# A change to a kernel

A Trainium2 kernel in raw Bass. Each change is traced through the code before it is run; then its result is given, and at the end why.

## The inputs

From the reference program:

~~~python
D_MODEL = 1024
BATCH = 1
SEQ = 1024
DEPTH = 1
DEC_BATCH = 8
DEC_SEQ = 8
PAST_LEN = 2048
PAGE_SIZE = 128
HEAD_DIM = 64
H_DIFF = 4
H_SB = 8
DIFF_W = H_DIFF * 2 * HEAD_DIM
SB_W = H_SB * HEAD_DIM
MIX_W = DIFF_W + SB_W
N_BUCKETS = 32
MAX_DISTANCE = 128
N_GROUPS = 4
EXPERTS_PER_GROUP = 4
TOP_K_INNER = 2
D_EXPERT = 256
Q_BLOCK = 128
NORM_EPS = 1e-6
SUBLN_EPS = 1e-5
kernel_name = 'hymba_diffattn_stickbreak_hmoe_step'
_drawn_inputs = setup_inputs
def setup_inputs(seed: int = 0) -> dict:
    key = jax.random.key(seed)
    ks = jax.random.split(key, 24)
    n_pages = PAST_LEN // PAGE_SIZE
    n_pool = (DEC_BATCH * n_pages * 5) // 4
    nrm = lambda k, s, sc: jax.random.normal(k, s, jnp.float32) * sc
    page_table = jax.random.permutation(ks[0], n_pool)[:DEC_BATCH * n_pages].reshape(DEC_BATCH, n_pages).astype(jnp.int32)
    return {
        'x_prompt': nrm(ks[1], (BATCH, SEQ, D_MODEL), 1.0),
        'x_sample': nrm(ks[2], (DEC_BATCH, DEC_SEQ, D_MODEL), 1.0),
        'cache_kv_diff': nrm(ks[3], (n_pool, PAGE_SIZE, DEPTH, 2, H_DIFF, 2 * HEAD_DIM), 1.0),
        'cache_kv_sb': nrm(ks[4], (n_pool, PAGE_SIZE, DEPTH, 2, H_SB, HEAD_DIM), 1.0),
        'page_table': page_table,
        'rel_bias': nrm(ks[5], (N_BUCKETS, H_DIFF), 0.5),
        'g_mix': 1.0 + nrm(ks[6], (DEPTH, D_MODEL), 0.02),
        'w_in': nrm(ks[7], (DEPTH, D_MODEL, 3 * MIX_W), D_MODEL ** -0.5),
        'lambda_q1': nrm(ks[8], (DEPTH, HEAD_DIM), 0.1),
        'lambda_k1': nrm(ks[9], (DEPTH, HEAD_DIM), 0.1),
        'lambda_q2': nrm(ks[10], (DEPTH, HEAD_DIM), 0.1),
        'lambda_k2': nrm(ks[11], (DEPTH, HEAD_DIM), 0.1),
        'subln_g': 1.0 + nrm(ks[12], (DEPTH, 2 * HEAD_DIM), 0.02),
        'w_out': nrm(ks[13], (DEPTH, MIX_W, D_MODEL), MIX_W ** -0.5),
        'g_ffn': 1.0 + nrm(ks[14], (DEPTH, D_MODEL), 0.02),
        'w_group': nrm(ks[15], (DEPTH, D_MODEL, N_GROUPS), D_MODEL ** -0.5),
        'b_group': nrm(ks[16], (DEPTH, N_GROUPS), 0.01),
        'w_erouter': nrm(ks[17], (DEPTH, D_MODEL, N_GROUPS, EXPERTS_PER_GROUP), D_MODEL ** -0.5),
        'b_erouter': nrm(ks[18], (DEPTH, N_GROUPS, EXPERTS_PER_GROUP), 0.01),
        'w_gate': nrm(ks[19], (DEPTH, N_GROUPS, EXPERTS_PER_GROUP, D_MODEL, D_EXPERT), D_MODEL ** -0.5),
        'w_up': nrm(ks[20], (DEPTH, N_GROUPS, EXPERTS_PER_GROUP, D_MODEL, D_EXPERT), D_MODEL ** -0.5),
        'w_down': nrm(ks[21], (DEPTH, N_GROUPS, EXPERTS_PER_GROUP, D_EXPERT, D_MODEL), D_EXPERT ** -0.5),
        'g_final': 1.0 + nrm(ks[22], (D_MODEL,), 0.02),
    }
def setup_inputs(seed=0):
    import zlib
    import numpy as np
    out = dict(_drawn_inputs(seed))
    spreads = {}
    factors = {'lambda_k1': 6.469,
     'lambda_q2': 6.595,
     'subln_g': 10.841,
     'b_group': 19.628,
     'b_erouter': 27.828,
     'g_final': 7.972,
     'g_ffn': 3.515}
    for name, (base, spread) in spreads.items():
        noise = np.random.default_rng([zlib.crc32(name.encode()), seed]).standard_normal(out[name].shape)
        drawn = base * np.exp(spread * noise) if base else spread * noise
        out[name] = __import__('jax').numpy.asarray(drawn.astype(out[name].dtype))
    for name, factor in factors.items():
        out[name] = (out[name] * factor).astype(out[name].dtype)
    return out
~~~

## The kernel

This version passes the check below. Parts that the changes do not touch are left out, as marked.

~~~python
import math
from contextlib import ExitStack
import numpy as np
import concourse.bass as bass
from concourse import mybir
from concourse.alu_op_type import AluOpType as ALU
ACT = mybir.ActivationFunctionType
AX = mybir.AxisListType
F32 = mybir.dt.float32
I32 = mybir.dt.int32
F32R = mybir.dt.float32r
D_MODEL = 1024
# ... lines 13 to 27 left out
P = 128
KC = D_MODEL // P
N_SAMPLE = DEC_BATCH * DEC_SEQ
PT = SEQ // P
TILES = PT + 1
# ... lines 33 to 41 left out
ROW_PLACES = 3
# ... lines 43 to 66 left out
    before, t.held = t.held, ExitStack()
    make(*args)
    before.close()
def clear_left(pool, t):
    for one in t.left:
        pool.sem_clear(one)
# ... lines 73 to 87 left out
def project(nc, t):
    with ExitStack() as ctx:
        sems = []
# ... lines 91 to 94 left out
        def sem(name):
            sems.append(t.held.enter_context(nc.semaphore(name)))
            return sems[-1]
# ... lines 98 to 114 left out
        g_T = sb("g_mix_T", [P, KC])
# ... lines 116 to 128 left out
        g_loaded = sem("g_mix_loaded")
        w_loaded = [sem(f"w_in_loaded{k}") for k in range(KC)]
        hi_done, lo_done = sem("xT_hi_done"), sem("xT_lo_done")
        squares, summed, across_sum = sem("squares_done"), sem("squares_summed_by_lane"), sem("squares_summed_across")
        means, rstd = sem("means_done"), sem("rstd_done")
# ... lines 134 to 141 left out
        w_view = t.w_in.rearrange("(k p) n -> k p n", p=P)
        assert all(t.uses.place[use] == n and use[0] == "keys" for n, use in enumerate(t.uses.order[0:AHEAD_PAGES]))
        tables = Tables(nc, ctx, sems, t, [row_ps[:, n, :] for n in range(2)], by_distance)
# ... lines 145 to 159 left out
        with nc.Block() as block:
            @block.sync
            def _(sp):
                def load_xT(n):
                    if n >= TILES:
                        return
                    if n >= XT_PLACES:
                        sp.wait_ge(lo_done, 2 * (n - XT_PLACES) + 2)
                        sp.wait_ge(squares, n - XT_PLACES + 1)
                    sp.dma_start(x_T[:, n % XT_PLACES, :, :], t.xT[n].rearrange("p (k c) -> p k c", c=P))\
# ... lines 170 to 240 left out
            def _(pool):
                for n in range(TILES):
                    pool.wait_ge(means, n + 1)
                    pool.tensor_tensor(ss[:, 1, n:n + 1], ss[:, 0, n:n + 1], t.neg_half[:, :], ALU.pow).then_inc(rstd, 1)
            @block.tensor
            def _(pe):
# ... lines 247 to 276 left out
                                                 start=(k == 0 and m == 0), stop=(k == KC - 1 and m == 2))
                        else:
                            at = slice(a * P, a * P + P)
                            pairs = ((hT_hi, w_hi), (hT_lo, w_hi), (hT_hi, w_lo)) if a < PT else ((hT_hi, w_hi), (hT_hi, w_lo))
                            for m, (h, w) in enumerate(pairs):
                                last = pe.matmul(pj_ps[:, n % PJ_BANKS, :], h[:, k, at], w[g % 2][:, k, :],
                                                 start=(k == 0 and m == 0), stop=(k == KC - 1 and m == len(pairs) - 1))
                    last.then_inc(pj_done, 1)
                def sum_across(n):
                    pe.wait_ge(summed, n + 1)
                    if n >= 2:
                        pe.wait_ge(means, n - 1)
                    pe.matmul(row_ps[:, n % 2, 0:1], diag[:, n * P:n * P + P], t.ones[:, 0:1], start=True, stop=True)\
                      .then_inc(across_sum, 1)
                def rstd_across(c):
                    c0, c1 = CHUNKS[c]
                    if c == 0:
                        pe.wait_ge(diag_done, TILES)
                    pe.matmul(row_ps[:, c % 2, 0:c1 - c0], t.ones[:, :], diag[:, c0:c1], start=True, stop=True)\
                      .then_inc(across, 1)
                for step in steps:
                    g, n, _ = step
                    product(step)
                    if g == 0 and n:
                        for tile in range(2) if n == 1 else (n,):
                            sum_across(tile)
                    for one in turned_after(step):
                        turn_k(one)
                    if number[step] >= last_of(0):
                        after = number[step] - last_of(0)
                        if after < len(CHUNKS):
                            rstd_across(after)
                        elif after < len(CHUNKS) + H_DIFF + 1:
                            tables.bias(pe, after - len(CHUNKS), row_kept)
# ... lines 311 to 317 stand in the diff
                    at, cols = slice(4 * half, 4 * half + 4), slice(n * P, n * P + live(n))
                    low = hT_lo[:, at, cols] if n < PT else hT_hi[:, at, PT * P + N_SAMPLE:PT * P + 2 * N_SAMPLE]
                    dve.tensor_tensor(low, x_T[:, n % XT_PLACES, at, 0:live(n)], hT_hi[:, at, cols].bitcast(F32),
                                      ALU.subtract).then_inc(lo_done, 1)
                def low_w(g, k):
                    dve.wait_ge(w_hi_done, g * KC + k + 1)
                    dve.scalar_tensor_tensor(w_lo[g % 2][:, k, :], w_raw[:, k, :], g_T[:, k:k + 1],
                                             w_hi[g % 2][:, k, :].bitcast(F32), ALU.mult, ALU.subtract)\
                       .then_inc(w_lo_done, 1)
                def keep_turned(step):
                    n, m = turned[step], staged[step]
                    dve.wait_ge(tr_done, n + 1)
                    if m >= 3:
                        dve.wait_ge(qkT_stored[m % 3], 16 * (m // 3))
                    scale, cols = HEAD ** -0.5 if GROUPS[step[0]][1] == "q" else 1.0, 4 * live(step[1])
                    dve.tensor_scalar_mul(qkT[:, m % 3, 0:cols], tr_ps[:, n % 3, 0:cols], scale).then_inc(tr_kept, 1)
                def fold_rows(step):
                    n, r = number[step], in_rows[step]
                    high, low = slice(0, N_SAMPLE), slice(N_SAMPLE, 2 * N_SAMPLE)
                    dve.wait_ge(pj_done, n + 1)
                    if step[0] == 0:
                        dve.wait_ge(rstd, PT + 1)
                    dve.tensor_scalar_mul(low_rows[step[0] > 0], pj_ps[low, n % PJ_BANKS, :], ss[low, 1, PT:PT + 1]).then_inc(low_taken, 1)
                    row_free(dve, r)
                    dve.wait_ge(rows_kept, r)
                    dve.wait_ge(low_taken, folded.index(step) + 1)
                    dve.scalar_tensor_tensor(proj[high, r % 3, :], pj_ps[high, n % PJ_BANKS, :], ss[high, 1, PT:PT + 1], low_rows[step[0] > 0],
                                             ALU.mult, ALU.add).then_inc(rows_kept, 1)
                def keep_columns(step):
                    n, m = number[step], staged[step]
                    c0, c1 = CHUNKS[step[2]]
                    dve.wait_ge(pj_done, n + 1)
                    dve.wait_ge(row_kept, len(CHUNKS))
                    if m >= 3:
                        dve.wait_ge(qkT_stored[m % 3], 16 * (m // 3))
                    dve.tensor_tensor(qkT[:, m % 3, 0:c1 - c0], pj_ps[:, n % PJ_BANKS, 0:c1 - c0], rstd_row[:, c0:c1],
                                      ALU.mult).then_inc(cols_kept, 1)
                def sum_squares(n):
                    dve.wait_ge(squares, n + 1)
                    dve.tensor_reduce(diag[:, n * P:n * P + P], rstd_row[:, 0:D_MODEL].rearrange("p (k c) -> p c k", c=P),
                                      axis=AX.X, op=ALU.add).then_inc(summed, 1)
                def mean_square(n):
                    dve.wait_ge(across_sum, n + 1)
                    dve.tensor_scalar(ss[:, 0, n:n + 1], row_ps[:, n % 2, 0:1], 1.0 / D_MODEL, NORM_EPS, ALU.mult, ALU.add)\
# ... lines 362 to 367 stand in the diff
                        low_x(k - 2)
                sum_squares(0)
                sum_squares(1)
                for step in steps:
                    g, n, _ = step
                    at = number[step] - number[of_group[g][0]]
                    if g == 0 and n >= 2:
                        mean_square(n)
                    if g == 0 and n + 2 < TILES:
                        low_x(2 * n + 4)
                        low_x(2 * n + 5)
                        sum_squares(n + 2)
                    for one in turned_after(step):
                        keep_turned(one)
                    if step == steps[0]:
                        mean_square(0)
                        mean_square(1)
                    if step in in_cols:
                        keep_columns(step)
                    if step in folded:
                        fold_rows(step)
                    if at < KC and g + 1 < len(GROUPS):
                        low_w(g + 1, at)
                    if step == of_group[0][-1]:
                        tables.widen(dve)
                    after = number[step] - last_of(0) - len(CHUNKS)
                    if 0 <= after < H_DIFF + 1:
                        tables.keep(dve, after)
                    if g == 2 and at == 1:
# ... lines 397 to 404 stand in the diff
                    act.activation(hT_hi[:, 4 * half:4 * half + 4, n * P:n * P + live(n)],
                                   x_T[:, n % XT_PLACES, 4 * half:4 * half + 4, 0:live(n)], ACT.Copy).then_inc(hi_done, 1)
                def square(n):
                    if n:
                        act.wait_ge(summed, n)
                    act.activation(rstd_row[:, 0:D_MODEL], x_T[:, n % XT_PLACES, :, :].rearrange("p k c -> p (k c)"),
                                   ACT.Square).then_inc(squares, 1)
                def high_w(g, k):
                    act.wait_ge(w_loaded[k], 16 * (g + 1))
                    if g >= 2 and k == 0:
                        act.wait_ge(pj_done, last_of(g - 2))
                    act.activation(w_hi[g % 2][:, k, :], w_raw[:, k, :], ACT.Copy, scale=g_T[:, k:k + 1])\
                       .then_inc(w_hi_done, 1)
                def keep_rows(step):
                    n, r = number[step], in_rows[step]
                    tile = step[1]
                    act.wait_ge(pj_done, n + 1)
                    if step[0] == 0:
                        act.wait_ge(rstd, tile + 1)
                    row_free(act, r)
                    if r and by_row[r - 1] in folded:
                        act.wait_ge(rows_kept, r)
                    act.activation(proj[:, r % 3, :], pj_ps[:, n % PJ_BANKS, :], ACT.Copy, scale=ss[:, 1, tile:tile + 1])\
                       .then_inc(rows_kept, 1)
                def diagonal(n):
                    act.activation(diag[:, n * P:n * P + P], t.ident[:, :], ACT.Copy, scale=ss[:, 1, n:n + 1])\
                       .then_inc(diag_done, 1)
                def keep_across(c):
                    c0, c1 = CHUNKS[c]
                    act.wait_ge(across, c + 1)
# ... lines 435 to 443 stand in the diff
                        high_x(k - 2)
                act.wait_ge(warm, 1)
                square(0)
                square(1)
                for step in steps:
                    g, n, _ = step
                    at = number[step] - number[of_group[g][0]]
                    if g == 0 and n + 2 < TILES:
                        high_x(2 * n + 4)
                        high_x(2 * n + 5)
                        square(n + 2)
                    if g == 1 and at < len(CHUNKS):
                        keep_across(at)
                    if step in in_rows and step not in folded:
                        keep_rows(step)
                    if g == 0:
                        if n == PT:
                            act.wait_ge(rstd, PT + 1)
                        diagonal(n)
                    if at < KC and g + 1 < len(GROUPS):
                        high_w(g + 1, at)
                    if g == 1 and at == len(CHUNKS) + 1:
                        tables.exps_of_sums(act)
        t.proj_stores = [(rows_stored[u], 16 * len(row_stores[u])) for u in range(3)] + \
            [(qkT_stored[u], 16 * len(range(u, len(staged), 3))) for u in range(3)] + \
            [(v_stored[u], 16 * len(v_stores[u])) for u in range(3)]
        t.left = sems
def table_places(nc, ctx, t):
    def keep(name, shape, dt=F32):
        return ctx.enter_context(nc.sbuf_tensor(name, shape, dt))
    t.q_heads = keep("sample_q_by_head", [P, DEC_BATCH, BLOCKS, 2, DEC_SEQ])
    t.near_dec = keep("near_bias_sample", [P, 2, PAGE + DEC_SEQ])
    t.neg_lambda = keep("neg_lambda", [P, 1])
    t.row_factor = keep("row_factor", [P, 1])
    t.sub_g = keep("sub_g", [P, 1])
    t.pages = keep("page_ids", [1, DEC_BATCH * N_PAGES], I32)
class Tables:
    def __init__(self, nc, ctx, sems, t, banks, by_distance):
        def sb(name, shape, dt=F32):
            return ctx.enter_context(nc.sbuf_tensor(name, shape, dt))
        def sem(name):
            sems.append(t.held.enter_context(nc.semaphore(name)))
            return sems[-1]
# ... lines 487 to 502 left out
    def loads(self, sp):
# ... lines 504 to 507 left out
        sp.dma_start(self.rb[0:N_BUCKETS, 0:H_DIFF], t.rel_bias).then_inc(self.rb_loaded, 16)
        for n, v in enumerate((t.lambda_q1, t.lambda_k1, t.lambda_q2, t.lambda_k2)):
            sp.dma_start(self.lam_in[:, n, :], v.partition_broadcast(P)).then_inc(self.lam_loaded, 16)
        sp.dma_start(self.g_in[:, :], t.subln_g.rearrange("(p a) -> p a", a=1)).then_inc(self.lam_loaded, 16)
        sp.dma_start(self.halves[:, :], t.half_map).then_inc(self.lam_loaded, 16)
        sp.dma_start(t.pages[:, :], t.page_table.rearrange("(a s) n -> a (s n)", a=1)).then_inc(self.pages_loaded, 16)
# ... lines 514 to 708 left out
class PageUses:
    def __init__(self):
# ... lines 711 to 720 left out
        for k in range(BLOCKS):
            self.add(("w_out", None, None, k), n % PAGE_PLACES, held, turns)
# ... lines 723 to 743 left out
def load_page(sp, t, use):
    name, kind, it, s = use
    place = t.uses.place[use]
    for e in range(PAIR):
        page = t.page_ids.of(name, it * PAIR + e, page_at(kind, s))
        src = ((t.cache_kT_d, t.cache_kT_s) if name == "keys" else (t.cache_v_d, t.cache_v_s))[kind]
# ... lines 750 to 752 left out
    kind, it = turn // TURNS, turn % TURNS
    for e in range(PAIR):
        at = SEQ + (it * PAIR + e) * DEC_SEQ
        sp.dma_start(t.new_v[0:DEC_SEQ, turn % 2, e, :, :], (t.new_kvd, t.new_kvs)[kind][at:at + DEC_SEQ, HALF_W:2 * HALF_W])\
          .then_inc(t.new_v_loaded[turn % 2], 16)
def attention(nc, t, kind):
    with ExitStack() as ctx:
        sems = []
# ... lines 761 to 764 left out
        def sem(name):
            sems.append(t.held.enter_context(nc.semaphore(f"{name}_{kind}")))
            return sems[-1]
# ... lines 768 to 865 left out
        with nc.Block() as block:
            @block.sync
            def _(sp):
                def load_next(*step):
                    for use in pages_of_step(kind, step):
# ... lines 871 to 873 left out
                        if after[0] == "w_out":
# ... lines 875 to 877 left out
                def load_w_out(k, place):
                    sp.dma_start(t.w_out_raw(k), t.w_out[k * P:(k + 1) * P, :]).then_inc(t.w_out_loaded[k], 16)
# ... lines 880 to 943 left out
            def _(pool):
# ... lines 945 to 948 left out
                def rstd(it, i):
# ... lines 950 to 956 left out
                if kind == DIFF:
                    for it in range(TURNS):
                        for i in range(PT):
                            rstd(it, i)
# ... lines 961 to 1352 left out
        if kind == STICK:
            sems += t.page_loaded + t.qk_loaded + t.v_loaded + t.oT_stored + [t.near_stick_loaded]
            sems += t.new_v_loaded + [t.new_kT_loaded]
            sems += t.rows_stored + t.qkT_stored + t.v_stored
        t.left = sems
# ... lines 1358 to 1369 left out
def mix_out(nc, t):
    with ExitStack() as ctx:
        sems = []
# ... lines 1373 to 1376 left out
        def sem(name):
            sems.append(t.held.enter_context(nc.semaphore(name)))
            return sems[-1]
# ... lines 1380 to 1387 left out
        g_T = sb("g_ffn_T", [P, KC])
# ... lines 1389 to 1394 left out
        xT = sb("x1T_tile", [P, KC, P])
# ... lines 1396 to 1406 left out
        r_loaded, g_loaded = sem("routers_loaded"), sem("g_ffn_row_loaded")
# ... lines 1408 to 1414 left out
        squares, rstd_step, rstd, h_done = sem("squares2_done"), sem("rstd2_step"), sem("rstd2_done"), sem("h2_done")
# ... lines 1416 to 1418 left out
        step, sums, roots = sem("sample_step"), sem("sample_sums"), sem("sample_roots")
# ... lines 1420 to 1431 left out
        with nc.Block() as block:
            @block.sync
            def _(sp):
# ... lines 1435 to 1450 left out
                with nc.allow_non_contiguous_dma(reason="routers by rows of 4 and 16 columns"):
# ... lines 1452 to 1455 left out
                    sp.dma_start(g_T[:, :], t.g_ffn.rearrange("(k p) -> p k", p=P)).then_inc(r_loaded, 16)
                sp.dma_start(b_route[:, 0:N_GROUPS], t.b_group.partition_broadcast(P)).then_inc(r_loaded, 16)
                sp.dma_start(b_route[:, N_GROUPS:N_LOGITS], t.b_erouter.partition_broadcast(P)).then_inc(r_loaded, 16)
                sp.dma_start(g_row[:, :], t.g_ffn.partition_broadcast(P)).then_inc(g_loaded, 16)
# ... lines 1460 to 1472 left out
            def _(pe):
# ... lines 1474 to 1508 left out
                def route_parts(n):
# ... lines 1510 to 1514 left out
                    for k0 in range(0, KC, GROUPS_OF_K):
                        for j in range(GROUPS_OF_K):
                            last = pe.matmul(parts_ps[ROUTE_COLS * j:ROUTE_COLS * (j + 1), 0:P],
                                             w_route[:, k0 + j, :], xT[:, k0 + j, :],
# ... lines 1519 to 1545 left out
            def _(dve):
# ... lines 1547 to 1553 left out
                def residual(n, c):
                    m = 2 * n + c
                    cols = slice(c * BANK, (c + 1) * BANK)
                    if c == 0:
                        dve.wait_ge(x_loaded[n % 2], 16 * (n // 2 + 1))
                        if n >= 2:
                            dve.wait_ge(x1_stored[n % 2], 16 * (n // 2))
                            dve.wait_ge(h_done, n - 1)
                            dve.wait_ge(squares, n - 1)
# ... lines 1563 to 1566 left out
                def keep_logits(n):
                    dve.wait_ge(lg_done, n + 1)
                    dve.wait_ge(rstd, n + 1)
                    dve.scalar_tensor_tensor(t.logits[:, n, :], lg_ps[:, 0:N_LOGITS], ss[:, n % 2, 2:3], b_route[:, :],
                                             ALU.mult, ALU.add).then_inc(lg_kept, 1)
                def h_rows(n):
                    if n == 0:
                        dve.wait_ge(g_loaded, 16)
                    dve.wait_ge(rstd, n + 1)
# ... lines 1576 to 1601 left out
                def sample_norms():
                    dve.wait_ge(roots, 1)
# ... lines 1604 to 1624 left out
                for k in range(KC):
                    dve.tensor_scalar_mul(w_route[:, k, 0:N_LOGITS], w_rows[:, k, :], g_T[:, k:k + 1]).then_inc(route_ready, 1)
# ... lines 1627 to 1644 left out
            def _(pool):
                clear_left(pool, t)
                pool.memset(zero_y, 0.0).then_inc(zeroed, 1)
                for n in range(TILES):
                    u = n % 2
                    pool.wait_ge(squares, n + 1)
# ... lines 1651 to 1656 left out
                    pool.tensor_tensor(ss[:, u, 2:3], ss[:, u, 1:2], t.neg_half[:, :], ALU.pow).then_inc(rstd, 1)
            @block.scalar
            def _(act):
# ... lines 1660 to 1670 left out
                def square_sum(n):
                    act.wait_ge(x1_done, 2 * n + 2)
                    if n:
                        act.wait_ge(squares, n)
                    if n >= 2:
                        act.wait_ge(rstd_step, n - 1)
                    act.activation(square, x1[:, n % 2, :], ACT.Square, accum_out=ss[:, n % 2, 0:1])\
                       .then_inc(squares, 1)
                def keep_turned(n):
                    for half in range(2):
# ... lines 1681 to 1683 left out
                        act.activation(xT[:, 4 * half:4 * half + 4, :], xT_ps[:, half, :], ACT.Copy).then_inc(xT_kept, 1)
# ... lines 1685 to 1694 left out
                for n in range(TILES):
# ... lines 1696 to 1700 left out
                    if n == 4:
                        act.wait_ge(step, COPIED + 1)
                        act.activation(s_rms[:, :], s_rms[:, :], ACT.Sqrt).then_inc(roots, 1)
                keep_turned(LAST)
                keep_parts(LAST)
        t.left = sems + t.w_out_loaded + t.oT_loaded
# ... lines 1707 to 1711 left out
    t.before = keep("before_less_one", [P, P])
# ... lines 1713 to 1725 left out
def expert_places(nc, ctx, t):
# ... lines 1727 to 1741 left out
    t.x1_loaded = [ctx.enter_context(nc.semaphore(f"x1_loaded{n}")) for n in range(TILES)]
    t.g_final_loaded = ctx.enter_context(nc.semaphore("g_final_loaded"))
    t.w_ahead = [ctx.enter_context(nc.semaphore(f"expert_ahead{n}")) for n in range(W_AHEAD)]
    t.added = ctx.enter_context(nc.semaphore("expert_rows_added"))
    t.rows_loaded = [ctx.enter_context(nc.semaphore(f"slot_rows_loaded{n}")) for n in range(ROW_PLACES)]
# ... lines 1747 to 1753 left out
def gather_rows(pool, t, tile):
    pool.indirect_dma_start(t.slot_rows[:, tile % ROW_PLACES, :], None, t.h2[:, :],
                            bass.IndirectOffsetOnAxis(ap=t.slot_tok[:, tile:tile + 1], axis=0))\
        .then_inc(t.rows_loaded[tile % ROW_PLACES], 16)
def route(nc, t):
    with ExitStack() as ctx:
        sems = []
        def sb(name, shape, dt=F32):
            return ctx.enter_context(nc.sbuf_tensor(name, shape, dt))
        def sem(name):
            sems.append(t.held.enter_context(nc.semaphore(name)))
            return sems[-1]
        G, J, E = N_GROUPS, PER_GROUP, N_EXPERTS
# ... lines 1767 to 1773 left out
        one = sb("one_hot", [P, 2, TILES, J])
# ... lines 1775 to 1817 left out
        with nc.Block() as block:
            @block.vector
            def _(dve):
# ... lines 1821 to 1844 left out
                first_max(el[:, :, :], top[:, 0, :, :], one[:, 0, :, :])
                link(dve.scalar_tensor_tensor(el[:, :, :], one[:, 0, :, :], NEG, el[:, :, :], ALU.mult, ALU.add))
                link(dve.tensor_reduce(top[:, 1, :, :], el[:, :, :], axis=AX.X, op=ALU.max))
                first_max(el[:, :, :], top[:, 1, :, :], one[:, 1, :, :])
                link(dve.tensor_tensor(top[:, 2, :, :], top[:, 1, :, :], top[:, 0, :, :], ALU.subtract))
                t.n_wdiff = done[0]
                for k in range(TOP_K):
                    link(dve.tensor_tensor(hot[:, k, :, :, :], wide(one[:, k, :, :].unsqueeze(2), S4),
# ... lines 1853 to 1989 left out
        t.left = sems + [t.route_loaded]
def load_final_inputs(engine, t):
    engine.dma_start(t.g_final_row, t.g_final.partition_broadcast(P)).then_inc(t.g_final_loaded, 16)
    for n in range(TILES):
        engine.dma_start(t.x1_rows[:, n, :], t.x1[n * P:(n + 1) * P, :]).then_inc(t.x1_loaded[n], 16)
def experts(nc, t):
    with ExitStack() as ctx:
        sems = []
# ... lines 1998 to 2001 left out
        def sem(name):
            sems.append(t.held.enter_context(nc.semaphore(name)))
            return sems[-1]
        class TileCount:
            def __init__(self, name, per):
                self.sem, self.per = sem(name), per
            def reached(self, engine, tile, k=0):
                if tile >= 0:
                    engine.wait_ge(self.sem, tile * self.per + k + 1)
        w_gu, w_dn, rows, rows_loaded = t.w_gu, t.w_dn, t.slot_rows, t.rows_loaded
        gu_split = t.gu_split
        xT = sb("slot_rows_T", [P, 2, 2, KC, P], F32R)
        gate = sb("silu_gate", [P, 2, D_EXPERT])
        act_rows = sb("expert_act", [P, 2, D_EXPERT])
        aT = sb("expert_act_T", [P, 2, FK, P])
        y = sb("expert_out", [P, 2, D_MODEL])
        gu_ps = ps("gate_up_ps", [P, 2, GU])
        xT_ps = ps("slot_rows_T_ps", [P, 2, BANK])
        aT_ps = ps("act_T_ps", [P, BANK])
        y_ps = ps("expert_out_ps", [P, 2, BANK])
        gu_loaded = [sem(f"w_gate_up_loaded{n}") for n in range(W_PLACES)]
        dn_loaded = [sem(f"w_down_loaded{n}") for n in range(W_PLACES)]
        xT_done, xT_hi, xT_kept = TileCount("xT_in_psum", 2), TileCount("xT_hi_kept", 2), TileCount("xT_kept", 2)
        gu_hi, gu_lo = TileCount("w_gate_up_hi", 2), TileCount("w_gate_up_lo", 2)
        gu_done, silu = TileCount("gate_up_in_psum", 1), TileCount("silu_done", 1)
        a_done, aT_done = TileCount("act_done", 1), TileCount("aT_in_psum", 1)
        aT_kept = TileCount("aT_kept", 1)
        y_done = TileCount("y_in_psum", 2)
        y_kept = [TileCount("y_half0_kept", 1), TileCount("y_half1_kept", 1)]
        whole_T = y[:, 1, :].rearrange("p (k c) -> p k c", c=P)
        used_after_norm = len(sems)
        x, g_row = t.x1_rows, t.g_final_row
        ss = sb("sum_squares3", [P, 3, TILES])
        eps = sb("norm_eps", [P, 2])
        out_stored = sem("out_stored")
# ... lines 2037 to 2042 stand in the diff
        def place(engine, tile):
            return engine.value_load(t.tile_place[0:1, tile:tile + 1], min_val=0, max_val=W_PLACES - 1)
        PRODUCTS = ((0, 0), (1, 0), (0, 1))
        with nc.Block() as block:
            @block.sync
            def _(sp):
                for tile in range(MOE_TILES):
                    e = sp.value_load(t.tile_expert[0:1, tile:tile + 1], min_val=0, max_val=N_EXPERTS - 1)
                    load = sp.value_load(t.tile_load[0:1, tile:tile + 1], min_val=0, max_val=1)
                    at = place(sp, tile)
                    if tile < W_AHEAD:
                        sp.wait_ge(t.w_ahead[tile], 48)
                    gu_lo.reached(sp, tile - W_PLACES, 1)
                    if tile == W_PLACES:
                        gu_done.reached(sp, 0)
                    own_wait(sp, t)
                    for n, w in enumerate((t.w_gate, t.w_up)):
                        sp.dma_start(w_gu[:, bass.ds(at, 1), n, :, :].rearrange("p a k n -> p (a k) n"),
                                     w[bass.ds(e, 1), :, :].rearrange("e (p k) n -> p (e k) n", p=P),
                                     cond=load).then_inc(gu_loaded[tile % W_PLACES], 16)
                    y_done.reached(sp, tile - W_PLACES, 1)
                    own_wait(sp, t)
                    sp.dma_start(w_dn[:, bass.ds(at, 1), :, :].rearrange("p a k n -> p (a k) n"),
                                 t.w_down[bass.ds(e, 1), :, :].rearrange("e (k p) n -> p (e k) n", p=P),
                                 cond=load).then_inc(dn_loaded[tile % W_PLACES], 16)
                wanted = sp.value_load(t.adds_wanted[0:1, 0:1], min_val=16 * N_EXPERTS, max_val=16 * MOE_TILES)
                sp.wait_ge(t.added, wanted)
                load_final_inputs(sp, t)
                for n in range(TILES):
                    sp.wait_ge(normed, n + 1)
                    sp.dma_start(t.y[n * P:n * P + live(n), :], x[0:live(n), n, :]).then_inc(out_stored, 16)
                sp.wait_ge(out_stored, 16 * TILES)
            @block.gpsimd
            def _(pool):
                for tile in range(1, ROW_PLACES):
                    gather_rows(pool, t, tile)
                pool.memset(eps[:, 0:1], NORM_EPS).then_inc(eps_ready, 1)
                clear_left(pool, t)
                def add_rows(tile):
                    for c in range(2):
                        y_kept[c].reached(pool, tile)
                    if tile:
                        pool.wait_ge(t.added, 16 * tile)
                    pool.indirect_dma_start(t.x1[:, :], bass.IndirectOffsetOnAxis(ap=t.slot_out[:, tile:tile + 1], axis=0),
                                            y[:, tile % 2, :], None, compute_op=ALU.add).then_inc(t.added, 16)
                behind = ROW_PLACES + 2
                for tile in range(ROW_PLACES, MOE_TILES + behind):
                    if tile < MOE_TILES:
                        xT_done.reached(pool, tile - ROW_PLACES, 1)
                        gather_rows(pool, t, tile)
                    if tile >= behind:
                        add_rows(tile - behind)
# ... lines 2095 to 2100 stand in the diff
                def turn_rows(tile):
                    pe.wait_ge(rows_loaded[tile % ROW_PLACES], 16 * (tile // ROW_PLACES) + 16)
                    for half in range(2):
                        xT_kept.reached(pe, tile - 1, half)
                        for k in range(4):
                            last = pe.transpose(xT_ps[:, half, k * P:(k + 1) * P],
                                                rows[:, tile % ROW_PLACES, (4 * half + k) * P:(4 * half + k + 1) * P],
                                                t.ident[:, :])
                        last.then_inc(xT_done.sem, 1)
                def gate_up(tile):
                    u = tile % 2
                    if tile == 0:
                        pe.wait_ge(t.w_ahead[0], 48)
                        for k in range(KC):
                            if k % 4 == 0:
                                xT_hi.reached(pe, 0, k // 4)
                            last = pe.matmul(gu_ps[:, 0, :].rearrange("p (c n) -> p c n", c=2), whole_T[:, k, :],
                                             w_gu[:, place_ahead(0), :, k, :], start=(k == 0), stop=(k == KC - 1))
                        last.then_inc(gu_done.sem, 1)
                        return
                    xT_kept.reached(pe, tile, 1)
                    a_done.reached(pe, tile - 2)
                    for k in range(KC):
                        if k % 4 == 0:
                            gu_lo.reached(pe, tile, k // 4)
                        for m, (a, b) in enumerate(PRODUCTS):
                            last = pe.matmul(gu_ps[:, u, :], xT[:, u, a, k, :], gu_split[:, u, b, k, :],
                                             start=(k == 0 and m == 0), stop=(k == KC - 1 and m == 2))
                    last.then_inc(gu_done.sem, 1)
                def turn_act(tile):
                    u = tile % 2
                    a_done.reached(pe, tile)
                    aT_kept.reached(pe, tile - 1)
# ... lines 2134 to 2163 left out
            def _(dve):
# ... lines 2165 to 2173 left out
                def split_rows(tile):
                    for half in range(2):
                        at, u = slice(4 * half, 4 * half + 4), tile % 2
                        xT_hi.reached(dve, tile, half)
                        dve.tensor_tensor(xT[:, u, 1, at, :], xT_ps[:, half, :].rearrange("p (k c) -> p k c", c=P),
                                          xT[:, u, 0, at, :].bitcast(F32), ALU.subtract).then_inc(xT_kept.sem, 1)
# ... lines 2180 to 2185 left out
                def keep_y(tile):
                    u = tile % 2
                    y_done.reached(dve, tile, 1)
                    if tile >= 2:
                        dve.wait_ge(t.added, 16 * (tile - 1))
# ... lines 2191 to 2204 left out
                for m, (n0, n1) in enumerate(NORMS):
                    dve.wait_ge(roots, m + 2)
                    dve.reciprocal(ss[:, 2, n0:n1], ss[:, 1, n0:n1]).then_inc(rstd, 1)
                    dve.wait_ge(rstd, m + 1)
                    for n in range(n0, n1):
                        dve.scalar_tensor_tensor(x[:, n, :], x[:, n, :], ss[:, 2, n:n + 1], g_row, ALU.mult, ALU.mult)\
                           .then_inc(normed, 1)
            @block.scalar
            def _(act):
# ... lines 2214 to 2224 left out
                def split_rows(tile):
                    u = tile % 2
                    for half in range(2):
# ... lines 2228 to 2230 left out
                        act.activation(xT[:, u, 0, at, :] if tile else whole_T[:, at, :],
# ... lines 2232 to 2242 left out
                    act.activation(aT[:, u, :, :], aT_ps[:, 0:FK * P].rearrange("p (k c) -> p k c", c=P), ACT.Copy)\
                       .then_inc(aT_kept.sem, 1)
                def keep_y(tile):
                    u = tile % 2
                    y_done.reached(act, tile, 0)
                    if tile >= 2:
                        act.wait_ge(t.added, 16 * (tile - 1))
                    act.activation(y[:, u, 0:BANK], y_ps[:, 0, :], ACT.Copy, scale=t.slot_gate[:, tile:tile + 1])\
                       .then_inc(y_kept[0].sem, 1)
                act.sem_inc(gu_hi.sem, gu_hi.per)
                split_rows(0)
                for tile in range(MOE_TILES):
                    if tile + 1 < MOE_TILES:
                        split_gu(tile + 1)
                    swish(tile)
                    if tile + 1 == MOE_TILES:
                        act.wait_ge(eps_ready, 1)
                        act.activation(eps[:, 1:2], eps[:, 0:1], ACT.Sqrt).then_inc(roots, 1)
                    if tile + 1 < MOE_TILES:
                        split_rows(tile + 1)
                    keep_act(tile)
                    if tile:
                        keep_y(tile - 1)
                keep_y(MOE_TILES - 1)
                for m, (n0, n1) in enumerate(NORMS):
                    for n in range(n0, n1):
                        act.wait_ge(t.x1_loaded[n], 16)
                        if n:
                            act.wait_ge(squares, n)
                        act.activation(t.square3, x[:, n, :], ACT.Square, accum_out=ss[:, 0, n:n + 1]).then_inc(squares, 1)
                    act.wait_ge(squares, n1)
                    act.activation(ss[:, 1, n0:n1], ss[:, 0, n0:n1], ACT.Sqrt, scale=1.0 / D_MODEL, bias=eps[:, 0:1])\
                       .then_inc(roots, 1)
# ... lines 2276 to 2282 stand in the diff
    ratio = np.maximum(n, 1).astype(np.float32) / np.float32(exact)
    large = exact + (np.log(ratio) / np.float32(math.log(MAX_DISTANCE / exact)) * np.float32(N_BUCKETS - exact))\
        .astype(np.int32)
    return np.where(n < exact, n, np.minimum(large, N_BUCKETS - 1))
def host_constants():
    n = 2 * P - 1 - np.arange(DIST)
    table = np.zeros((N_BUCKETS + 2, DIST), np.float32)
    seen = n >= 0
    table[buckets_of(np.maximum(n, 0))[seen], np.arange(DIST)[seen]] += 1
    table[N_BUCKETS - 1, seen] -= 1
    table[N_BUCKETS, n < 0] = NEG
    table[N_BUCKETS + 1, n <= 0] = NEG
    mask_rows = np.zeros((2, H_DIFF + 1), np.float32)
    mask_rows[0, :H_DIFF] = 1
    mask_rows[1, H_DIFF] = 1
    half = np.arange(P) // DEC_SEQ % 2
    half_map = np.stack([1 - half, half], 1).astype(np.float32)
    rank = np.tile(np.arange(N_GROUPS, 0, -1, dtype=np.float32), (TILES, 1))
    spare = np.zeros((P, TILES), np.float32)
    spare[N_SAMPLE:, PT] = N_SLOTS + np.arange(N_SAMPLE, P)
    before = np.triu(np.ones((P, P), np.float32), 1) - 1
    token = (np.arange(TILES)[None] * P + np.arange(P)[:, None] + 1).astype(np.float32)
    more = {"rank_const": rank, "spare_const": spare,
            "before_const": before, "token_const": token,
# ... lines 2307 to 2313 stand in the diff
def step_kernel(nc, t):
    def scratch(name, shape, dt=F32):
        return nc.dram_tensor(name, shape, dt).ap()
    t.qT = scratch("scratch_qT", (P, BLOCKS, ALL))
    t.kT = scratch("scratch_kT", (P, BLOCKS, ALL))
    t.v_by_head = scratch("scratch_v", (2, KIND_BLOCKS, P, PT, P))
    t.oT = scratch("scratch_oT", (P, BLOCKS, ALL))
    t.bias_dram = scratch("scratch_bias", (H_DIFF + 1, P, DIST))
    t.near_dram = scratch("scratch_near", (H_DIFF, P, NEAR))
    t.x1 = scratch("scratch_x1", (ALL + P, D_MODEL))
    t.h2 = scratch("scratch_h2", (ALL, D_MODEL))
    t.held, t.left = ExitStack(), []
    with ExitStack() as ctx:
        constants(nc, ctx, t)
        t.logits = ctx.enter_context(nc.sbuf_tensor("logits", [P, TILES, N_LOGITS], F32))
        with ExitStack() as att:
            table_places(nc, att, t)
            with ExitStack() as ahead:
                page_places(nc, ahead, t, "pages_ahead")
                t.pages_ahead = t.page_rows
            t.uses = PageUses()
            t.page_loaded = [att.enter_context(nc.semaphore(f"page_loaded{n}")) for n in range(PAGE_PLACES)]
            t.rows_stored = [att.enter_context(nc.semaphore(f"rows_stored{u}")) for u in range(3)]
            t.v_stored = [att.enter_context(nc.semaphore(f"v_by_head_stored{u}")) for u in range(3)]
            t.qkT_stored = [att.enter_context(nc.semaphore(f"qkT_stored{u}")) for u in range(3)]
            stage(t, project, nc, t)
            page_places(nc, att, t, "pages")
            t.sample_o = att.enter_context(nc.sbuf_tensor("sample_o", [P, DEC_BATCH, P], F32))
            t.head_oT = att.enter_context(nc.sbuf_tensor("head_oT", [P, 2, SEQ], F32))
            t.oT_tiles = att.enter_context(nc.sbuf_tensor("oT_tiles", [P, O_PLACES, FAR_BLOCKS, P], F32))
            t.oT_loaded = [ctx.enter_context(nc.semaphore(f"oT_loaded{u}")) for u in range(O_PLACES)]
            t.w_out_raw = lambda k: t.page_rows[:, t.uses.place["w_out", None, None, k], :, :, :].rearrange("p e b n -> p (e b n)")
            taken = {t.uses.place["w_out", None, None, k] for k in range(BLOCKS)}
            t.free_rows = [n for n in range(PAGE_PLACES) if n not in taken]
            t.w_out_loaded = [att.enter_context(nc.semaphore(f"w_out_loaded{k}")) for k in range(BLOCKS)]
            with ExitStack() as heads:
                head_places(nc, heads, t)
                stage(t, attention, nc, t, DIFF)
                stage(t, attention, nc, t, STICK)
            route_constants(nc, ctx, t)
            stage(t, mix_out, nc, t)
        expert_places(nc, ctx, t)
        with ExitStack() as parts:
            t.gu_split = parts.enter_context(nc.sbuf_tensor("w_gate_up_split", [P, 2, 2, KC, GU], F32R))
            stage(t, route, nc, t)
            stage(t, experts, nc, t)
        t.held.close()
def kernel(**inputs):
    import concourse.bacc as bacc
    from types import SimpleNamespace
    from concourse.bass_utils import run_bass_kernel_spmd
    a = {k: np.asarray(v) for k, v in inputs.items()}
    n_pool = a["cache_kv_diff"].shape[0]
    host = host_constants()
    x_sample = a["x_sample"].reshape(N_SAMPLE, D_MODEL)
    host["x"] = np.concatenate([a["x_prompt"].reshape(SEQ, D_MODEL), x_sample, x_sample])
    host["xT"] = host["x"].reshape(TILES, P, KC, P).transpose(0, 3, 2, 1).reshape(TILES, P, KC * P)
    for name, cache in (("d", a["cache_kv_diff"]), ("s", a["cache_kv_sb"])):
        cache = cache.reshape(n_pool, PAGE, 2, KIND_BLOCKS, P)
        host["cache_kT_" + name] = cache[:, :, 0].transpose(0, 3, 2, 1).reshape(n_pool, P, HALF_W)
        host["cache_v_" + name] = cache[:, :, 1].reshape(n_pool, PAGE, HALF_W)
    host["w_erouter"] = a["w_erouter"][0].reshape(D_MODEL, N_EXPERTS)
    host["b_erouter"] = a["b_erouter"][0].reshape(N_EXPERTS)
    for name in ("w_gate", "w_up"):
        host[name] = a[name][0].reshape(N_EXPERTS, D_MODEL, D_EXPERT)
# ... lines 2379 to 2385 stand in the diff
    arrays, dram = {}, {}
    for name in INPUTS:
        arrays[f"in_{name}"] = np.ascontiguousarray(host[name])
        dram[name] = nc.dram_tensor(f"in_{name}", host[name].shape, mybir.dt.from_np(host[name].dtype),
                                    kind="ExternalInput").ap()
    for name in OUTPUTS:
        dram[name] = nc.dram_tensor(f"out_{name}", (ALL, D_MODEL), F32, kind="ExternalOutput").ap()
    step_kernel(nc, SimpleNamespace(**dram))
    r = run_bass_kernel_spmd(nc, [arrays], core_ids=[0]).results[0]
    def rows(name, *shape):
        out = r[f"out_{name}"]
        return out[0:SEQ].reshape(1, SEQ, *shape), out[SEQ:SEQ + N_SAMPLE].reshape(DEC_BATCH, DEC_SEQ, *shape)
    y_p, y_s = rows("y", D_MODEL)
    kvd_p, kvd_s = rows("new_kvd", 1, 2, H_DIFF, 2 * HEAD)
    kvs_p, kvs_s = rows("new_kvs", 1, 2, H_SB, HEAD)
    return y_p, y_s, kvd_p, kvs_p, kvd_s, kvs_s
~~~

## The check

Each version is built for the chip and then run in the instruction-level simulator with its race detector on. The run must end, and the outputs must be finite and agree with the reference within bounds. A version can fail by a data race, a semaphore race, a deadlock, NaN or inf, wrong values, a read of memory that it has not written, or a refusal by the build. The simulator fills memory that was never written with NaN and refuses most reads of bytes that still belong to an earlier tile.

## Change 1, to the kernel above

~~~diff
--- before.py
+++ after.py
@@ -311,7 +311,6 @@
             @block.vector
             def _(dve):
                 tables.zeros(dve)
-                dve.wait_ge(g_loaded, 16)
                 def low_x(m):
                     n, half = m // 2, m % 2
                     dve.wait_ge(hi_done, m + 1)
@@ -362,6 +361,7 @@
                        .then_inc(means, 1)
                 low_x(0)
                 low_x(1)
+                dve.wait_ge(g_loaded, 16)
                 for k in range(KC):
                     low_w(0, k)
                     if k in (4, 5):
@@ -397,8 +397,7 @@
                         tables.rest(dve)
             @block.scalar
             def _(act):
-                with nc.allow_non_contiguous_dma(reason="one small vector"):
-                    act.dma_start(g_T[:, :], t.g_mix.rearrange("(k p) -> p k", p=P)).then_inc(g_loaded, 16)
+                act.dma_start(g_T[:, :], t.g_mix_T).then_inc(g_loaded, 16)
                 def high_x(m):
                     n, half = m // 2, m % 2
                     act.wait_ge(xT_loaded[n % XT_PLACES], 16 * (n // XT_PLACES + 1))
@@ -435,9 +434,9 @@
                     act.activation(rstd_row[:, c0:c1], row_ps[:, c % 2, 0:c1 - c0], ACT.Copy, scale=HEAD ** -0.5)\
                        .then_inc(row_kept, 1)
                 act.activation(rstd_row[:, 0:1], t.neg_half[:, :], ACT.Copy).then_inc(warm, 1)
-                act.wait_ge(g_loaded, 16)
                 high_x(0)
                 high_x(1)
+                act.wait_ge(g_loaded, 16)
                 for k in range(KC):
                     high_w(0, k)
                     if k in (4, 5):
@@ -2037,6 +2036,7 @@
         squares, eps_ready, roots = sem("squares3_done"), sem("norm_eps_ready"), sem("roots3_done")
         rstd, normed = sem("rstd3_done"), sem("out_done")
         NORMS = ((0, 1), (1, 3), (3, 5), (5, 7), (7, TILES))
+        passed_by_norm = [squares, roots, rstd, eps_ready] + t.x1_loaded
         passed_by_all = sems[0:used_after_norm] + t.w_ahead + t.x1_stored + t.h_stored + [t.g_final_loaded]
         def live(n):
             return P if n < PT else N_SAMPLE
@@ -2095,6 +2095,9 @@
                 pool.wait_ge(t.added, 16 * MOE_TILES)
                 pool.wait_ge(normed, 1)
                 for one in passed_by_all:
+                    pool.sem_clear(one)
+                pool.wait_ge(normed, TILES)
+                for one in passed_by_norm:
                     pool.sem_clear(one)
             @block.tensor
             def _(pe):
@@ -2276,7 +2279,7 @@
         with nc.Block() as block:
             @block.gpsimd
             def _(pool):
-                for one in [one for one in sems if one not in passed_by_all] + t.rows_loaded + t.x1_loaded + [t.added]:
+                for one in [one for one in sems if one not in passed_by_all + passed_by_norm] + t.rows_loaded + [t.added]:
                     pool.sem_clear(one)
 def buckets_of(n):
     exact = N_BUCKETS // 2
@@ -2307,7 +2310,7 @@
             "sum_map": np.tile(np.eye(COL_TILE, dtype=np.float32), (P // COL_TILE, 1)),
             "column_const": np.arange(P, dtype=np.float32)}
     return more | {"bucket_table": table, "mask_rows": mask_rows, "half_map": half_map, "eye": np.eye(P, dtype=np.float32)}
-INPUTS = ["x", "xT", "cache_kT_d", "cache_v_d", "cache_kT_s", "cache_v_s", "page_table", "rel_bias", "g_mix", "w_in", "lambda_q1", "lambda_k1", "lambda_q2",
+INPUTS = ["x", "xT", "cache_kT_d", "cache_v_d", "cache_kT_s", "cache_v_s", "page_table", "rel_bias", "g_mix_T", "w_in", "lambda_q1", "lambda_k1", "lambda_q2",
           "lambda_k2", "subln_g", "w_out", "g_ffn", "w_group", "b_group", "w_erouter", "b_erouter", "w_gate", "w_up",
           "w_down", "g_final", "eye", "bucket_table", "mask_rows", "half_map", "rank_const", "column_const", "spare_const", "before_const", "token_const", "sum_map"]
 OUTPUTS = ["y", "new_kvd", "new_kvs"]
@@ -2379,7 +2382,8 @@
     host["w_down"] = a["w_down"][0].reshape(N_EXPERTS, D_EXPERT, D_MODEL)
     for name in ("page_table", "rel_bias", "g_final"):
         host[name] = a[name]
-    for name in ("g_mix", "w_in", "lambda_q1", "lambda_k1", "lambda_q2", "lambda_k2", "subln_g", "w_out", "g_ffn",
+    host["g_mix_T"] = a["g_mix"][0].reshape(KC, P).T
+    for name in ("w_in", "lambda_q1", "lambda_k1", "lambda_q2", "lambda_k2", "subln_g", "w_out", "g_ffn",
                  "w_group", "b_group"):
         host[name] = a[name][0]
     nc = bacc.Bacc("TRN2", target_bir_lowering=False, num_devices=1)
~~~

### Trace

1. The diff, in order.
 - (a) DVE in `project`: the wait on `g_loaded` leaves the head of the stream and returns after `low_x(0)`, `low_x(1)`, before the first `low_w`. Touches `g_T`, `hT_lo`, `w_lo`.
 - (b) ACT in `project`: the DMA into `g_T` [128, 8] now reads `t.g_mix_T` and drops the non-contiguous allowance.
 - (c) ACT: the wait on `g_loaded` moves behind `high_x(0)`, `high_x(1)`, before the first `high_w`.
 - (d) `experts`: a new list `passed_by_norm` = squares, roots, rstd, eps_ready and the nine `x1_loaded`.
 - (e) Pool: after clearing `passed_by_all`, it waits `normed` at TILES = 9 and clears the new list.
 - (f) The last block no longer clears those.
 - (g) `INPUTS` renames `g_mix` to `g_mix_T`.
 - (h) The host builds `g_mix_T`, and `g_mix` leaves the copied names.

2. (g), (h), values. `a["g_mix"]` is (1, 1024), so `[0].reshape(KC, P).T` has shape (128, 8) and entry [p, k] = g[k*128 + p]. The old access was `t.g_mix.rearrange("(k p) -> p k", p=P)`, which also puts g[k*128 + p] at [p, k]. Trial: p = 3, k = 2 gives g[259] both ways; p = 127, k = 7 gives g[1023] both ways. `.T` alone is a strided view, but `arrays[...] = np.ascontiguousarray(host[name])` copies it to dense order, and the DRAM tensor takes `host[name].shape` = (128, 8). The values match.

3. (g), names. Does anything still ask for `t.g_mix`? The namespace is `SimpleNamespace(**dram)`, keyed by `INPUTS`, so `t.g_mix_T` exists and `t.g_mix` does not. The only printed use of `t.g_mix` is the replaced DMA. The loop over the host names no longer lists `g_mix`, and `host["g_mix_T"]` is written before `for name in INPUTS` reads it. The DRAM name is `in_g_mix_T` and the SBUF tensor is `g_mix_T`: distinct strings. The unprinted lines of `project` might name `t.g_mix`, but nothing printed suggests a second reader.

4. (b), legality. The destination is `g_T[:, :]`, [128, 8] fp32; the source is [128, 8] fp32 with a last dim of 8 contiguous elements, 32 bytes per partition. The Trainium skill's DMA page says a strided last dim lowers to one descriptor per element; here the last dim is contiguous, so the allowance has no job left. The issuer is ACT, an HWDGE issuer, with no cast and no transpose. The increment is 16, and both waits ask for 16, the full count.

5. (a), DVE order. Does any DVE instruction read `g_T` before the moved wait? The stream is `tables.zeros(dve)`, the function definitions, `low_x(0)`, `low_x(1)`, then `dve.wait_ge(g_loaded, 16)`, then `low_w(0, 0)`. `low_x(0)` reads `x_T` and `hT_hi`, writes `hT_lo`, and waits `hi_done` at 1; `low_x(1)` waits at 2. Neither names `g_T`. `low_w(0, k)` for k = 0..7 reads `g_T[:, k:k + 1]` behind the wait. The body of `tables.zeros` is left out; the wait stood after that call before too, so its protection is unchanged.

6. (c), ACT order. `high_x(0)` waits `xT_loaded[0]` and copies `x_T` to `hT_hi` with no scale from `g_T`. The warm-up activation reads `t.neg_half`. The first reader is `high_w(0, 0)` with `scale=g_T[:, k:k + 1]`, after the moved wait. Later groups follow on the same stream. Since a sequencer passes its waits in program order, every reader sits behind a passed wait.

7. Deadlock from the move? ACT issues its DMA first, then `high_x(0)` and `high_x(1)`, which need only the loads of `x_T`. DVE needs `hi_done` at 1 and 2, which come from those. Neither precedes something that waits for `g_T`. `load_xT` for n >= XT_PLACES waits `lo_done` and `squares`, but tile 0 needs no such wait. There is no cycle; `hi_done` merely arrives sooner.

8. (e), the clears. For each semaphore, is every wait and every increment finished before Pool's clear? Pool passes `wait_ge(normed, 9)`. DVE increments `normed` once per n over NORMS: 1 + 2 + 2 + 2 + 2 = 9, so the ninth is the last final scaling.
 - `rstd`: DVE increments it five times and waits m + 1, the last being 5, before the last two `normed` increments. All increments are met by that wait.
 - `roots`: one from the eps Sqrt plus five in the loop gives 6. DVE waits m + 2, the last being 6, before those same increments.
 - `squares`: ACT increments nine times and waits `n1` = 9 ahead of the last Sqrt, whose `roots` increment DVE waited for. The earlier waits `squares >= n` stand before it on ACT.

9. `eps_ready`: Pool's memset increments it once; ACT waits 1 before the eps Sqrt, well before the later `roots`. `x1_loaded[n]`: SP's `load_final_inputs` gives 16 to each of nine; ACT waits 16 on each n = 0..8 before squaring. The DMA page says only the full 16 means every engine has posted its increment, and 16 is what is waited for, so no engine's increment can land after the clear. The chain DMA, ACT, `roots`, DVE, `normed`, Pool covers all thirteen semaphores.

10. Could a wait on one of them remain after `normed` = 9? Printed waits: SP has `normed` and `out_stored`; ACT ends with the fifth Sqrt; DVE ends with the last scaling; PE has no printed wait on them. `normed` is not cleared here, so SP's waits `normed >= n + 1` stay valid. Part of DVE's body is left out, but it lies before the norm loop and hence before `normed` = 9.

11. Double or missing clears, (d) and (f). `used_after_norm = len(sems)` is taken before squares, eps_ready, roots and rstd are made, so `sems[0:used_after_norm]` does not contain them. The last block filters `passed_by_all + passed_by_norm`, and drops `+ t.x1_loaded`. Left for it are `out_stored`, `normed`, `rows_loaded` and `added`. Each semaphore is cleared once. `t.x1_loaded` is a list made in `expert_places`, which runs before `experts`, so the concatenation is valid.

12. Pool's new wait against deadlock: Pool has issued every `add_rows` and waited `added` at 16 * MOE_TILES before this point, and nothing after it on Pool feeds DVE, ACT or SP. SP's `wanted` wait on `added` has no link to the new wait, and `added` itself is still cleared in the last block.

13. Forecast. The riskiest new access is the clear of `roots`, `squares` and `x1_loaded` inside the live block. `dve.wait_ge(roots, m + 2)` with m = 4, followed by the ninth `normed`, closes it. The moved waits still precede `high_w(0, 0)` and `low_w(0, 0)`. The remaining doubt is a use of `g_mix` or of a norm semaphore in lines left out. The version is expected to pass.

Verdict before the run: it passes the check (chance of passing: 94 in 100).

### Result

The version passed the check. It also gave the right result on a Trainium2 chip.

## Why change 1 passed

A near version failed with a semaphore race:

~~~text
SemaphoreRace: Pool (I-22630) drains, which waits for semaphore $132  to reach 160, the software DGE's count for the DMAs it queued on it, but the semaphore is at 0 after being decremented or cleared by Pool (I-17360) without a dma_reset: on hardware Pool is still waiting (dma_reset the semaphore before clearing it).
~~~

From that version to this one:

~~~diff
--- before.py
+++ after.py
@@ -2095,5 +2095,5 @@
                 pool.wait_ge(t.added, 16 * MOE_TILES)
                 pool.wait_ge(normed, 1)
-                for one in passed_by_all + rows_loaded + [t.added]:
+                for one in passed_by_all:
                     pool.sem_clear(one)
                 pool.wait_ge(normed, TILES)
@@ -2280,5 +2280,5 @@
             @block.gpsimd
             def _(pool):
-                for one in [one for one in sems if one not in passed_by_all + passed_by_norm]:
+                for one in [one for one in sems if one not in passed_by_all + passed_by_norm] + t.rows_loaded + [t.added]:
                     pool.sem_clear(one)
 def buckets_of(n):
~~~

The easiest place to break is the early clearing on Pool, while its own block is still open. The printed waits cover the four compute semaphores and nine `x1_loaded`: the ninth `normed` follows DVE's wait for `roots` at 6, which follows ACT's waits on `squares` and every `x1_loaded[n]`.

The near version shows a second condition. It also cleared `rows_loaded + [t.added]` there, and those belong to DMAs that Pool itself queues, through `gather_rows` and `add_rows`. By the message, Pool's later drain still waits for the software DGE's count, and a clear without a `dma_reset` leaves that wait unmet, even though the DMAs' data had been awaited. Semaphore $132 is likely one of `rows_loaded`: 160 is ten DMAs of 16, while the bounds of `adds_wanted` put `t.added` at 256 or more.

What keeps this version right is the last block's list, `+ t.rows_loaded + [t.added]`, which clears them after the experts block and so, likely, after its drain. The newly moved `x1_loaded` escapes the rule because `load_final_inputs(sp, t)` issues from SP; the DMA page makes only GpSimd's DMAs software DGE. The drain rule comes from the message.

The trace in hindsight. Steps 8 and 9 decided the forecast: they recount `normed` 9, `roots` 6, `squares` 9 and thirteen semaphores correctly. Step 7 is false in "Neither precedes something that waits for `g_T`": `high_x(0)` and `high_x(1)` both stand before `act.wait_ge(g_loaded, 16)`; they merely need nothing from it. Step 12 is false in "SP's `wanted` wait on `added` has no link to the new wait": behind that wait SP issues `load_final_inputs(sp, t)`, whose `x1_loaded` lets ACT and DVE reach `normed`, so the new wait does depend on it; there is still no deadlock, because Pool has issued every `add_rows` and waited for `added` before it. Step 11 placed `rows_loaded` and `added` in the last block but never asked why they must stay there, so the drain's count went unseen. Steps 3 and 10 left unprinted uses open, and step 5 the body of `tables.zeros`; the pass settles these for the simulator, and the chip gave the right result.

To carry over. When semaphore clears move earlier into a running block, check beyond the last explicit wait: a semaphore counted by Pool's own DMAs must keep its value until Pool's drain, unless it is reset with `dma_reset`.
